# Expert-loop turnaround between jobs: scatter bank assignment, tensor and vector engine order around it, and removal of unused names

A Trainium2 kernel in raw Bass, reviewed for correctness before it was run.

## The reference

~~~python
import jax
import jax.numpy as jnp
from jax import lax
import numpy as np
D_MODEL = 1024
BATCH = 1
SEQ = 256
DEPTH = 2
D_GROUP = D_MODEL // 4
HEAD_DIM = 64
N_GROUP_HEADS = D_GROUP // HEAD_DIM
RWKV_LORA_DECAY = 64
RWKV_LORA_AAA = 64
RWKV_LORA_GATE = 128
RWKV_LN_EPS = 64e-5
DILATED_PATTERNS = ((128, 1), (512, 4), (2048, 16))
MLA_Q_RANK = D_MODEL // 4
MLA_KV_RANK = D_MODEL // 8
MLA_NOPE_DIM = 64
MLA_ROPE_DIM = 32
MLA_V_DIM = D_GROUP // N_GROUP_HEADS
HGRN_CHUNK = 16
D_FF = 2816
N_EXPERTS = 8
TOP_K = 2
D_FF_EXPERT = 3584
ROPE_THETA = 10000.0
RMS_EPS = 1e-6
ATTN_BLOCK = 128
NEG_INF = -1e30
RWKV_COLS = (D_GROUP, D_GROUP, D_GROUP, RWKV_LORA_DECAY, RWKV_LORA_AAA, RWKV_LORA_GATE)
N_RWKV_COLS = sum(RWKV_COLS)
N_DIL_COLS = 3 * D_GROUP
MLA_COLS = (MLA_Q_RANK, MLA_KV_RANK, MLA_ROPE_DIM)
N_MLA_COLS = sum(MLA_COLS)
N_HGRN_COLS = 4 * D_GROUP
MIXER_COLS = (N_RWKV_COLS, N_DIL_COLS, N_MLA_COLS, N_HGRN_COLS)
N_IN_COLS = sum(MIXER_COLS)
N_DENSE_LAYERS = (DEPTH + 1) // 2
N_MOE_LAYERS = DEPTH // 2
kernel_name = 'hybrid_rwkv7_dilated_mla_hgrn2_moe'
def split_cols(a, sizes):
    out, start = [], 0
    for s in sizes:
        out.append(a[..., start:start + s])
        start += s
    return out
def rms_norm(x, w):
    xf = x.astype(jnp.float32)
    y = xf * lax.rsqrt(jnp.mean(xf * xf, axis=-1, keepdims=True) + RMS_EPS)
    return (y * w).astype(x.dtype)
def rope_tables(positions, dim):
    inv_freq = 1.0 / (ROPE_THETA ** (jnp.arange(0, dim, 2, dtype=jnp.float32) / dim))
    ang = positions.astype(jnp.float32)[..., None] * inv_freq
    return jnp.cos(ang), jnp.sin(ang)
def apply_rope(x, cos, sin):
    half = x.shape[-1] // 2
    x1 = x[..., :half].astype(jnp.float32)
    x2 = x[..., half:].astype(jnp.float32)
    c, s = cos[:, None], sin[:, None]
    return jnp.concatenate([x1 * c - x2 * s, x2 * c + x1 * s], axis=-1).astype(x.dtype)
def to_heads(t, n_heads):
    b, s, _ = t.shape
    return t.reshape(b, s, n_heads, -1).transpose(0, 2, 1, 3)
def token_shift(a, mu):
    prev = jnp.pad(a, ((0, 0), (1, 0), (0, 0)))[:, :-1]
    return a + (prev - a) * mu
def rwkv7_time_mix(cols, mu, w0, w2, a0, a2, g2, k_k, k_a, r_k, ln_w, ln_b):
    b_, t_, _ = cols.shape
    h_, n_ = N_GROUP_HEADS, HEAD_DIM
    r, k, v, xw, xa, xg = split_cols(token_shift(cols, mu), RWKV_COLS)
    w = -jax.nn.softplus(-(w0 + jnp.tanh(xw) @ w2).astype(jnp.float32)) - 0.5
    decay = jnp.exp(-jnp.exp(w))
    a = jax.nn.sigmoid((a0 + xa @ a2).astype(jnp.float32))
    g = (jax.nn.sigmoid(xg) @ g2).astype(jnp.float32)
    heads = lambda t: t.reshape(b_, t_, h_, n_)
    kk = heads((k * k_k).astype(jnp.float32))
    kk = kk / jnp.maximum(jnp.sqrt(jnp.sum(kk * kk, axis=-1, keepdims=True)), 1e-12)
    k = k.astype(jnp.float32) * (1.0 + (a - 1.0) * k_a)
    r_h, k_h, v_h = heads(r.astype(jnp.float32)), heads(k), heads(v.astype(jnp.float32))
    w_h, a_h = heads(decay), heads(a)
    def step(state, inp):
        r_t, w_t, k_t, v_t, kk_t, a_t = inp
        s_kk = jnp.einsum('bhvk,bhk->bhv', state, kk_t)
        state = (state * w_t[:, :, None, :]
                 - s_kk[..., None] * (kk_t * a_t)[:, :, None, :]
                 + v_t[..., None] * k_t[:, :, None, :])
        return state, jnp.einsum('bhvk,bhk->bhv', state, r_t)
    xs = tuple(jnp.moveaxis(t, 1, 0) for t in (r_h, w_h, k_h, v_h, kk, a_h))
    s0 = jnp.zeros((b_, h_, n_, n_), jnp.float32)
    _, y = lax.scan(step, s0, xs)
    y = jnp.moveaxis(y, 0, 1)
    mean = jnp.mean(y, axis=-1, keepdims=True)
    var = jnp.mean((y - mean) ** 2, axis=-1, keepdims=True)
    y = ((y - mean) * lax.rsqrt(var + RWKV_LN_EPS)).reshape(b_, t_, D_GROUP) * ln_w + ln_b
    bonus = jnp.sum(r_h * k_h * r_k.reshape(h_, n_), axis=-1, keepdims=True) * v_h
    y = y + bonus.reshape(b_, t_, D_GROUP)
    return (y * g).astype(cols.dtype)
def banded_causal_attention(q, k, v, span):
    *lead, l_, hd = q.shape
    blk = span
    nb = -(-l_ // blk)
    pad = nb * blk - l_
    padw = [(0, 0)] * len(lead) + [(0, pad), (0, 0)]
    q, k, v = (jnp.pad(t, padw).reshape(*lead, nb, blk, hd) for t in (q, k, v))
    def with_prev(t):
        prev = jnp.concatenate([jnp.zeros_like(t[..., :1, :, :]), t[..., :-1, :, :]], axis=-3)
        return jnp.concatenate([prev, t], axis=-2)
    kb, vb = with_prev(k), with_prev(v).astype(jnp.float32)
    s = jnp.einsum('...qd,...kd->...qk', q, kb).astype(jnp.float32) * (hd ** -0.5)
    dist = (jnp.arange(blk)[:, None] + blk) - jnp.arange(2 * blk)[None, :]
    in_band = (dist >= 0) & (dist <= span)
    after_start = (jnp.arange(nb)[:, None, None] > 0) | (jnp.arange(2 * blk)[None, None, :] >= blk)
    s = jnp.where(in_band & after_start, s, NEG_INF)
    m = jnp.max(s, axis=-1, keepdims=True)
    p = jnp.exp(s - m)
    den = jnp.sum(p, axis=-1, keepdims=True)
    o = jnp.einsum('...qk,...kd->...qd', p, vb) / den
    lse = (m + jnp.log(den))[..., 0]
    o = o.reshape(*lead, nb * blk, hd)[..., :l_, :]
    lse = lse.reshape(*lead, nb * blk)[..., :l_]
    return o, lse
def dilated_attention(q, k, v):
    b_, h_, t_, hd = q.shape
    outs, lses = [], []
    for window, dil in DILATED_PATTERNS:
        l_ = t_ // dil
        def fold(a):
            return a.reshape(b_, h_, l_, dil, hd).swapaxes(2, 3)
        o, lse = banded_causal_attention(fold(q), fold(k), fold(v), window // dil)
        outs.append(o.swapaxes(2, 3).reshape(b_, h_, t_, hd))
        lses.append(lse.swapaxes(2, 3).reshape(b_, h_, t_))
    weights = jax.nn.softmax(jnp.stack(lses), axis=0)
    return jnp.sum(weights[..., None] * jnp.stack(outs), axis=0)
def blocked_causal_attention(q, k, v):
    b_, h_, t_, dq = q.shape
    nb = t_ // ATTN_BLOCK
    qb = jnp.moveaxis(q.reshape(b_, h_, nb, ATTN_BLOCK, dq), 2, 0)
    vf = v.astype(jnp.float32)
    kpos = jnp.arange(t_)
    scale = dq ** -0.5
    def attend(args):
        q_blk, blk_idx = args
        s = jnp.einsum('bhqd,bhkd->bhqk', q_blk, k).astype(jnp.float32) * scale
        qpos = blk_idx * ATTN_BLOCK + jnp.arange(ATTN_BLOCK)
        s = jnp.where(kpos[None, :] <= qpos[:, None], s, NEG_INF)
        return jnp.einsum('bhqk,bhkd->bhqd', jax.nn.softmax(s, axis=-1), vf)
    o = lax.map(attend, (qb, jnp.arange(nb)))
    return jnp.moveaxis(o, 0, 2).reshape(b_, h_, t_, v.shape[-1])
def mla_attention(cols, q_norm, w_uq, kv_norm, w_ukv, cos_r, sin_r):
    b_, t_, _ = cols.shape
    h_ = N_GROUP_HEADS
    c_q, c_kv, k_rope = split_cols(cols, MLA_COLS)
    q = to_heads(rms_norm(c_q, q_norm) @ w_uq, h_)
    kv = to_heads(rms_norm(c_kv, kv_norm) @ w_ukv, h_)
    q_nope, q_rope = q[..., :MLA_NOPE_DIM], q[..., MLA_NOPE_DIM:]
    k_nope, v = kv[..., :MLA_NOPE_DIM], kv[..., MLA_NOPE_DIM:]
    q_rope = apply_rope(q_rope, cos_r, sin_r)
    k_rope = apply_rope(k_rope[:, None], cos_r, sin_r)
    qf = jnp.concatenate([q_nope, q_rope], axis=-1)
    kf = jnp.concatenate([k_nope, jnp.broadcast_to(k_rope, (b_, h_, t_, MLA_ROPE_DIM))], axis=-1)
    o = blocked_causal_attention(qf, kf, v)
    return o.transpose(0, 2, 1, 3).reshape(b_, t_, h_ * MLA_V_DIM).astype(cols.dtype)
def gated_linear_recurrence_chunked(q, k, v, log_f):
    b_, h_, t_, dk = q.shape
    dv = v.shape[-1]
    c_ = HGRN_CHUNK
    n_ = t_ // c_
    q, k, v, log_f = (t.reshape(b_, h_, n_, c_, t.shape[-1]) for t in (q, k, v, log_f))
    b = jnp.cumsum(log_f, axis=3)
    b_end = b[:, :, :, c_ - 1:]
    causal = jnp.tril(jnp.ones((c_, c_), dtype=bool))[:, :, None]
    diff = b[:, :, :, :, None, :] - b[:, :, :, None, :, :]
    intra_decay = jnp.exp(jnp.where(causal, diff, NEG_INF))
    scores = jnp.einsum('bhnck,bhnsk,bhncsk->bhncs', q, k, intra_decay)
    o_intra = jnp.einsum('bhncs,bhnsv->bhncv', scores, v)
    chunk_update = jnp.einsum('bhnsk,bhnsv->bhnkv', k * jnp.exp(b_end - b), v)
    chunk_decay = jnp.exp(b_end[:, :, :, 0])
    def step(state, inp):
        upd, dec = inp
        return state * dec[..., None] + upd, state
    s0 = jnp.zeros((b_, h_, dk, dv), q.dtype)
    _, s_start = lax.scan(step, s0, (jnp.moveaxis(chunk_update, 2, 0), jnp.moveaxis(chunk_decay, 2, 0)))
    o_inter = jnp.einsum('bhnck,nbhkv->bhncv', q * jnp.exp(b), s_start)
    return (o_intra + o_inter).reshape(b_, h_, t_, dv)
def hgrn2_mixer(cols, lower_bound, g_norm):
    b_, t_, _ = cols.shape
    h_, n_ = N_GROUP_HEADS, HEAD_DIM
    q, f, i, g = split_cols(cols, (D_GROUP,) * 4)
    heads = lambda t: to_heads(t, h_).astype(jnp.float32)
    z = heads(f)
    lb = lower_bound.astype(jnp.float32).reshape(h_, n_)[:, None, :]
    forget = lb + (1.0 - lb) * jax.nn.sigmoid(z)
    log_f = jnp.log(forget)
    k = 1.0 - forget
    o = gated_linear_recurrence_chunked(heads(jax.nn.silu(q)), k, heads(i), log_f)
    o = o * lax.rsqrt(jnp.mean(o * o, axis=-1, keepdims=True) + RMS_EPS)
    o = o.transpose(0, 2, 1, 3).reshape(b_, t_, D_GROUP) * g_norm
    return (o * jax.nn.silu(g)).astype(cols.dtype)
def swiglu(h, w1, w3, w2):
    return (jax.nn.silu(h @ w1) * (h @ w3)) @ w2
def moe_swiglu(h, w_router, w1, w3, w2):
    logits = (h @ w_router).astype(jnp.float32)
    top_v, top_i = lax.top_k(logits, TOP_K)
    gates = jax.nn.softmax(top_v, axis=-1)
    combine = jnp.sum(jax.nn.one_hot(top_i, N_EXPERTS, dtype=jnp.float32) * gates[..., None], axis=-2)
    out = jnp.zeros_like(h)
    for e in range(N_EXPERTS):
        out = out + combine[..., e:e + 1].astype(h.dtype) * swiglu(h, w1[e], w3[e], w2[e])
    return out
def setup_inputs(seed: int = 0) -> dict:
    key = jax.random.key(seed)
    keys = jax.random.split(key, 40)
    counter = [0]
    def nxt():
        kk = keys[counter[0]]
        counter[0] += 1
        return kk
    def nrm(shape, scale):
        return scale * jax.random.normal(nxt(), shape, jnp.float32)
    def gain(shape):
        return 1.0 + 0.02 * jax.random.normal(nxt(), shape, jnp.float32)
    x = nrm((BATCH, SEQ, D_MODEL), 1.0)
    positions = (jax.random.randint(nxt(), (BATCH, 1), 0, SEQ, dtype=jnp.int32)
                 + jnp.arange(SEQ, dtype=jnp.int32)[None, :])
    return {
        'x': x,
        'positions': positions,
        'mix_norm': gain((DEPTH, D_MODEL)),
        'w_in': nrm((DEPTH, D_MODEL, N_IN_COLS), D_MODEL ** -0.5),
        'w_out': nrm((DEPTH, D_MODEL, D_MODEL), D_MODEL ** -0.5),
        'rwkv_mu': jax.random.uniform(nxt(), (DEPTH, N_RWKV_COLS), jnp.float32),
        'rwkv_w0': nrm((DEPTH, D_GROUP), 0.5) - 1.0,
        'rwkv_w2': nrm((DEPTH, RWKV_LORA_DECAY, D_GROUP), 0.5 * RWKV_LORA_DECAY ** -0.5),
        'rwkv_a0': nrm((DEPTH, D_GROUP), 0.1),
        'rwkv_a2': nrm((DEPTH, RWKV_LORA_AAA, D_GROUP), RWKV_LORA_AAA ** -0.5),
        'rwkv_g2': nrm((DEPTH, RWKV_LORA_GATE, D_GROUP), RWKV_LORA_GATE ** -0.5),
        'rwkv_k_k': nrm((DEPTH, D_GROUP), 0.05) + 0.85,
        'rwkv_k_a': gain((DEPTH, D_GROUP)),
        'rwkv_r_k': nrm((DEPTH, D_GROUP), 0.1),
        'rwkv_ln_w': gain((DEPTH, D_GROUP)),
        'rwkv_ln_b': nrm((DEPTH, D_GROUP), 0.02),
        'mla_q_norm': gain((DEPTH, MLA_Q_RANK)),
        'mla_w_uq': nrm((DEPTH, MLA_Q_RANK, N_GROUP_HEADS * (MLA_NOPE_DIM + MLA_ROPE_DIM)), MLA_Q_RANK ** -0.5),
        'mla_kv_norm': gain((DEPTH, MLA_KV_RANK)),
        'mla_w_ukv': nrm((DEPTH, MLA_KV_RANK, N_GROUP_HEADS * (MLA_NOPE_DIM + MLA_V_DIM)), MLA_KV_RANK ** -0.5),
        'hgrn_lb_logits': nrm((DEPTH, D_GROUP), 1.0),
        'hgrn_g_norm': gain((DEPTH, D_GROUP)),
        'ffn_norm': gain((DEPTH, D_MODEL)),
        'ffn_w1': nrm((N_DENSE_LAYERS, D_MODEL, D_FF), D_MODEL ** -0.5),
        'ffn_w3': nrm((N_DENSE_LAYERS, D_MODEL, D_FF), D_MODEL ** -0.5),
        'ffn_w2': nrm((N_DENSE_LAYERS, D_FF, D_MODEL), D_FF ** -0.5),
        'moe_router': nrm((N_MOE_LAYERS, D_MODEL, N_EXPERTS), D_MODEL ** -0.5),
        'moe_w1': nrm((N_MOE_LAYERS, N_EXPERTS, D_MODEL, D_FF_EXPERT), D_MODEL ** -0.5),
        'moe_w3': nrm((N_MOE_LAYERS, N_EXPERTS, D_MODEL, D_FF_EXPERT), D_MODEL ** -0.5),
        'moe_w2': nrm((N_MOE_LAYERS, N_EXPERTS, D_FF_EXPERT, D_MODEL), D_FF_EXPERT ** -0.5),
        'final_norm': gain((D_MODEL,)),
    }
def reference(x, positions, mix_norm, w_in, w_out, rwkv_mu, rwkv_w0, rwkv_w2, rwkv_a0, rwkv_a2,
              rwkv_g2, rwkv_k_k, rwkv_k_a, rwkv_r_k, rwkv_ln_w, rwkv_ln_b, mla_q_norm, mla_w_uq,
              mla_kv_norm, mla_w_ukv, hgrn_lb_logits, hgrn_g_norm, ffn_norm, ffn_w1, ffn_w3, ffn_w2,
              moe_router, moe_w1, moe_w3, moe_w2, final_norm):
    b_, t_, _ = x.shape
    cos_d, sin_d = rope_tables(positions, HEAD_DIM)
    cos_m, sin_m = rope_tables(positions, MLA_ROPE_DIM)
    lb_sm = jax.nn.softmax(hgrn_lb_logits.astype(jnp.float32), axis=0)
    lower_bounds = jnp.cumsum(lb_sm, axis=0) - lb_sm[0]
    for layer in range(DEPTH):
        h = rms_norm(x, mix_norm[layer])
        c_rwkv, c_dil, c_mla, c_hgrn = split_cols(h @ w_in[layer], MIXER_COLS)
        y_a = rwkv7_time_mix(c_rwkv, rwkv_mu[layer], rwkv_w0[layer], rwkv_w2[layer], rwkv_a0[layer],
                             rwkv_a2[layer], rwkv_g2[layer], rwkv_k_k[layer], rwkv_k_a[layer],
                             rwkv_r_k[layer], rwkv_ln_w[layer], rwkv_ln_b[layer])
        q_d, k_d, v_d = (to_heads(t, N_GROUP_HEADS) for t in split_cols(c_dil, (D_GROUP,) * 3))
        y_b = dilated_attention(apply_rope(q_d, cos_d, sin_d), apply_rope(k_d, cos_d, sin_d), v_d)
        y_b = y_b.transpose(0, 2, 1, 3).reshape(b_, t_, D_GROUP).astype(x.dtype)
        y_c = mla_attention(c_mla, mla_q_norm[layer], mla_w_uq[layer], mla_kv_norm[layer],
                            mla_w_ukv[layer], cos_m, sin_m)
        y_d = hgrn2_mixer(c_hgrn, lower_bounds[layer], hgrn_g_norm[layer])
        x = x + jnp.concatenate([y_a, y_b, y_c, y_d], axis=-1) @ w_out[layer]
        h = rms_norm(x, ffn_norm[layer])
        if layer % 2 == 0:
            j = layer // 2
            x = x + swiglu(h, ffn_w1[j], ffn_w3[j], ffn_w2[j])
        else:
            j = layer // 2
            x = x + moe_swiglu(h, moe_router[j], moe_w1[j], moe_w3[j], moe_w2[j])
    return rms_norm(x, final_norm)
_drawn_inputs = setup_inputs
def setup_inputs(seed=0):
    import zlib
    import numpy as np
    out = dict(_drawn_inputs(seed))
    spreads = {}
    factors = {'rwkv_k_k': 42.177,
     'rwkv_ln_b': 10.634,
     'mla_q_norm': 3.992,
     'mla_kv_norm': 4.609,
     'hgrn_g_norm': 11.633,
     'final_norm': 21.464,
     'rwkv_a0': 2.845,
     'rwkv_k_a': 5.832,
     'rwkv_ln_w': 8.0,
     'ffn_norm': 3.291}
    for name, (base, spread) in spreads.items():
        noise = np.random.default_rng([zlib.crc32(name.encode()), seed]).standard_normal(out[name].shape)
        drawn = base * np.exp(spread * noise) if base else spread * noise
        out[name] = jnp.asarray(drawn.astype(out[name].dtype))
    for name, factor in factors.items():
        out[name] = (out[name] * factor).astype(out[name].dtype)
    return out
~~~

## The kernel before

This version passed the check below.

Parts that the change does not touch are left out, as marked.

~~~python
from contextlib import ExitStack
import numpy as np
import concourse.bass as bass
from concourse import mybir
F32 = mybir.dt.float32
F32R = mybir.dt.float32r
I32 = mybir.dt.int32
U32 = mybir.dt.uint32
BF16 = mybir.dt.bfloat16
ALU = mybir.AluOpType
ACT = mybir.ActivationFunctionType
AX = mybir.AxisListType
P = 128
D = 1024
T = 256
DEPTH = 2
KT = D // P
TT = T // P
G = D // 4
GT = G // P
HD = 64
NH = G // HD
NM = NH * TT
N_IN = 3232
UQ = 96
FF = 2816
FE = 3584
NE = 8
C = P
MAXJOBS = 16
RWKV_EPS = 64e-5
RMS_EPS = 1e-6
DECAY = float(np.exp(np.float32(-0.5)))
NEG = -1e30
ROUND = 1.5 * 2.0 ** 23
TURN = (6.28125, 0.0019340515136718750, 1.2556659146e-06)
LEVELS = 7
UNITS = [(0, 256, False), (256, 256, False), (512, 256, False), (768, 256, False),
         (2208, 256, False), (2464, 256, False), (2720, 256, True), (2976, 256, False),
         (1024, 256, False), (1280, 256, False), (1536, 256, True),
         (1792, 256, False), (2048, 160, False)]
NU = len(UNITS)
J_R, J_K, J_V, J_X, J_HQ, J_HF, J_HI, J_HG, J_DQ, J_DK, J_DV, J_CQ, J_CKV, J_KR = \
    0, 2, 4, 6, 8, 10, 12, 14, 16, 18, 20, 22, 24, 25
NO = 4
LU = NU + NO
RING_M = 4
SLOTS = 6
UP, DOWN = ((4, 5), (2, 3)), (1, 0)
PARAMS = [("mix_norm", 8), ("rwkv_mu", 8), ("rwkv_w0", 2), ("rwkv_a0", 2), ("rwkv_k_k", 2), ("rwkv_k_a", 2),
          ("rwkv_r_k", 2), ("rwkv_ln_w", 2), ("rwkv_ln_b", 2), ("mla_q_norm", 2), ("mla_kv_norm", 1),
          ("hgrn_g_norm", 2), ("hgrn_lb_logits", 2), ("ffn_norm", 8)]
PCOL, _at = {}, 0
for _name, _n in PARAMS:
    PCOL[_name] = (_at, _n)
    _at += DEPTH * _n
PCOL["final_norm"] = (_at, KT)
NPAR = _at + KT
CCOL, _at = {}, 0
for _name, _n in [("id", P), ("ones", P), ("blk", P), ("r64", P), ("r96", UQ), ("upi", P), ("ups", P),
                  ("lv", LEVELS * P), ("dil", 3 * P), ("caus", 3 * P), ("iota", P), ("f64", 1), ("f96", 1),
                  ("eps_rms", 1), ("eps_ln", 1), ("zero", 1)]:
    CCOL[_name] = (_at, _n)
    _at += _n
NCONST = _at
# ... lines 66 to 110 left out
def program(nc, A, out):
    ctx = ExitStack()
    with ctx:
        mixer = ExitStack()
        def sb(name, shape, dt=F32, where=ctx):
            return where.enter_context(nc.sbuf_tensor(name, shape, dt))
# ... lines 117 to 119 left out
        def sem(name):
            if name not in sems:
                sems[name] = ctx.enter_context(nc.semaphore(name))
# ... lines 123 to 172 left out
        SW, SA, CS, CP, KK, KM, WT, WI, GG, BN = range(10)
# ... lines 174 to 190 left out
        gate = sb("gate", [P, 2, T])
        yj = sb("yj", [P, D])
        sel = sb("sel", [P, TT, C])
        selg = sb("selg", [P, TT, C])
        selt = sb("selt", [P, TT, C])
        hit = sb("hit", [P, 2, TT, C])
        pgt = sb("pgt", [P, T])
        rt = sb("rt", [P, T])
        jt = sb("jt", [P, 2 * MAXJOBS], I32)
        idx = sb("idx", [P, 16], U32)
        bank = [ctx.enter_context(nc.psum_tensor(f"bank{i}", [P, 512], F32)) for i in range(8)]
# ... lines 202 to 213 left out
        CH_D, CH_E = FF // P, FE // P
        PAIRS_D, PAIRS_E = CH_D // 2, CH_E // 2
# ... lines 216 to 223 left out
            return settle
        SUMS = [7] * (2 * DEPTH) + [0]
        def wait(eng, name, n):
            if not isinstance(n, int) or n > 0:
                eng.wait_ge(sem(name), n)
        def parity(slot):
            return 0 if slot in (*UP[0], DOWN[0]) else 1
        def slot_of(slot):
            return ring[:, slot] if slot < RING_M else ring2[:, slot - RING_M]
        unit_loads = [len([u for u in range(LU) if u % RING_M == s]) if s < RING_M else 0 for s in range(SLOTS)]
        dense_loads = [(PAIRS_D + 1 - parity(s)) // 2 for s in range(SLOTS)]
        def before(phase, s):
            return [0, unit_loads[s], unit_loads[s] + dense_loads[s], 2 * unit_loads[s] + dense_loads[s]][phase]
        class Run:
            def __init__(self, pairs, moe, stages, items, before_pairs, loads):
                self.pairs, self.moe = pairs, moe
                self.stages, self.items, self.before_pairs = stages, items, before_pairs
                self.loads = loads
                self.parts = 1 if moe else 2
            def up(self, m, part):
                if isinstance(m, int) and m == 0:
                    return self.stages + part, part
                return self.stages + 3 * m - 1 + part, (2, 0)[part]
            def down(self, m, last=False):
                if last:
                    return self.stages + 3 * self.pairs - 1, 2
                return self.stages + 3 * m + 4, 1
            def load(self, slot, half_m):
                return 16 * (self.loads(slot) + half_m + 1)
            def item(self, m):
                return self.items + self.parts * m
            def last_split(self, slot):
                m = max(q for q in range(self.pairs) if q % 2 == parity(slot))
                return 1 + (self.down(m, m == self.pairs - 1)[0] if slot in DOWN else self.up(m, 1)[0])
        dense = Run(PAIRS_D, False, 0, 0, 0, lambda s: before(1, s))
        def job(j):
            return Run(PAIRS_E, True, 3 * PAIRS_D + 3 * PAIRS_E * j, 2 * PAIRS_D + PAIRS_E * j,
                       PAIRS_D + PAIRS_E * j, lambda s: before(3, s) + PAIRS_E // 2 * j)
        TURNS = 4
        def up_bank(run, par, item):
            return bank[par if run.moe else 6 * par + item]
        def pe_up(pe, run, m, par, part, before_last=None):
            stage, buf = run.up(m, part)
            pe.wait_ge(sem("w_split"), stage + 1)
            if part == 0:
                wait(pe, "gated", run.item(m - 1))
            w = [b[:, buf].rearrange("p (k n) -> p k n", n=2 * T) for b in (wh, wl)]
            for item in range(run.parts):
                for kind in range(1 if run.moe else 2):
                    for k in range(4):
                        for n, (a, b) in enumerate(((0, 0), (0, 1), (1, 0))):
                            x = (xh, xl)[a][:, 4 * part + k]
                            kw = {"start": part == kind == k == n == 0, "stop": part == 1 and k == 3 and n == 2,
                                  "skip_group_check": True}
                            if before_last and k == 3 and n == 2:
                                pe.wait_ge(sem(before_last[0]), before_last[1])
                            if run.moe:
                                ins = nc.tensor.matmul(up_bank(run, par, 0)[:], x[:, 0:C], w[b][:, k], **kw)
                            else:
                                at = kind * T + item * P
                                ins = nc.tensor.matmul(up_bank(run, par, item)[:, kind * T:(kind + 1) * T],
                                                       w[b][:, k, at:at + P], x, **kw)
            ins.then_inc(sem("stage_used"), 1)
        def pe_turn_gated(pe, run, m):
            if run.moe:
                pe.wait_ge(sem("gated"), run.item(m) + 1)
                pe.wait_ge(sem("g_split"), run.before_pairs + m)
                for a in range(2):
                    ins = nc.tensor.transpose(bank[TURNS][:, a * P:(a + 1) * P], gate[:, 0, a * P:(a + 1) * P], cst("id"))
                ins.then_inc(sem("g_turned"), 1)
        def pe_down(pe, run, m, last=False):
            stage, buf = run.down(m, last)
            pe.wait_ge(sem("w_split"), stage + 1)
            pe.wait_ge(sem("g_split"), run.before_pairs + m + 1)
            w = [b[:, buf].rearrange("p (a n) -> p a n", a=2) for b in (wh, wl)]
            for o in range(2 if run.moe else KT):
                for a in range(2):
                    for g, b in ((gh, 0), (gh, 1), (gl, 0)):
                        if run.moe:
                            ins = nc.tensor.matmul(bank[2 + o][:], g[:, a, 0:C], w[b][:, a, o * 512:(o + 1) * 512],
                                                   start=False, stop=False, skip_group_check=True)
                        else:
                            ins = nc.tensor.matmul(bank[2 + o // 2][:, o % 2 * T:(o % 2 + 1) * T],
                                                   w[b][:, a, o * P:(o + 1) * P], g[:, a],
                                                   start=False, stop=False, skip_group_check=True)
                if last and not run.moe and o % 2 and o < KT - 1:
                    ins.then_inc(sem("acc_ready"), 1)
            ins.then_inc(sem("stage_used"), 1)
        def pe_steps(pe, run):
            def step(m, par):
                pe_up(pe, run, m, par, 0)
                pe_turn_gated(pe, run, m - 1)
                pe_up(pe, run, m, par, 1)
                pe_down(pe, run, m - 1)
            n = run.pairs - 1
# ... lines 319 to 326 left out
        def split_high(act, stage, buf, src, split):
            wait(act, "stage_used", stage - 2)
            for slot, n in src[1]:
                act.wait_ge(sem(f"w_ready{slot}"), n)
            o = split(wh[:, buf])
            nc.scalar.activation(o, src[0], ACT.Copy).then_inc(sem("w_high"), 1)
# ... lines 333 to 355 left out
        def act_gated_high(act, run, m):
# ... lines 357 to 359 left out
            else:
                act.wait_ge(sem("gated"), run.item(m) + 2)
                o, i = gh[:], gate[:]
            prev = run.stages if isinstance(m, int) and m == 0 else run.down(m - 1)[0] + 1
            wait(act, "stage_used", prev)
            nc.scalar.activation(o, i, ACT.Copy).then_inc(sem("g_high"), 1)
# ... lines 366 to 386 left out
        def act_end_a(act, run):
# ... lines 388 to 390 left out
            act_silu(act, run, m, par)
        def dve_gate(dve, run, m, par):
            for item in range(run.parts):
                dve.wait_ge(sem("silu_done"), run.item(m) + item + 1)
# ... lines 395 to 404 left out
        def dve_start(dve, run):
            up, down = splitter(dve, split_low, run)
            up(1, 0, 1, 1)
            dve_gate(dve, run, 0, 0)
            down(0, 0, 0)
        def dve_steps(dve, run):
            up, down = splitter(dve, split_low, run)
            def step(m, half_m, half_next, par):
                dve_gated_low(dve, run, m - 1)
                up(m + 1, half_next, 1 - par, 0)
                dve_gate(dve, run, m, par)
                up(m + 1, half_next, 1 - par, 1)
                down(m, half_m, par)
            steps(dve, run, step)
        def dve_end_a(dve, run):
            m, par = run.pairs - 1, (run.pairs - 1) % 2
            dve_gated_low(dve, run, m - 1)
            splitter(dve, split_low, run)[1](m, m // 2, par, True)
            dve_gate(dve, run, m, par)
        def pe_ffn_dense(pe):
            zero_acc((2, 3, 4, 5))
            for part in range(2):
                pe.wait_ge(sem("x_split"), x_before(0, 2) + part + 1)
                pe_up(pe, dense, 0, 0, part)
            pe_steps(pe, dense)
            pe_down(pe, dense, PAIRS_D - 1, True)
# ... lines 431 to 463 left out
        def act_unit_split(act, layer, u, part):
            slot, n = u % RING_M, unit_columns(u)
            act.wait_ge(sem(f"w_ready{slot}"), 16 * (before(2 * layer, slot) + u // RING_M + 1))
            wait(act, ("half_used", "unit_used")[part], layer * LU + u)
            nc.scalar.activation(mh[:, part, :, 0:n], ring[:, slot, 4 * part:4 * part + 4, 0:n], ACT.Copy
# ... lines 469 to 474 left out
        def pe_unit_half(pe, layer, u, part, o, lhs_is_weight):
            pe.wait_ge(sem("unit_split"), 2 * (layer * LU + u) + part + 1)
            groups = unit_columns(u) // P if lhs_is_weight else TT
            for c in range(groups):
                for k in range(4):
                    for n, (a, b) in enumerate(((0, 0), (0, 1), (1, 0))):
                        x, w = (xh, xl)[a][:, 4 * part + k], (mh, ml)[b][:, part, k]
                        l, r = (w[:, c * P:(c + 1) * P], x) if lhs_is_weight else (x[:, c * P:(c + 1) * P], w)
                        ins = nc.tensor.matmul(o[:, c * T:(c + 1) * T], l, r, start=part == c == k == n == 0,
                                               stop=part == 1 and k == 3 and n == 2, skip_group_check=True)
            return ins
        rtc = {}
# ... lines 487 to 504 left out
            return wide[:].rearrange("p (a b) t -> p a (b t)", a=TT)
        def pe_moe(pe, mm, turn):
            pe.wait_ge(sem("router_in"), 16)
            for k in range(KT):
                pe.wait_ge(sem("hT_ready"), 3 * KT + k + 1)
                for tt in range(TT):
                    ins = nc.tensor.matmul(bank[6][:, tt * NE:(tt + 1) * NE], hT[:, k, tt * P:(tt + 1) * P], router[:, k],
                                           start=k == tt == 0, stop=k == KT - 1, skip_group_check=True)
            ins.then_inc(sem("logits_ready"), 1)
            for b in range(4):
                for k in range(2):
                    for tt in range(TT):
                        turn(bank[b][:, tt * T + k * P:tt * T + (k + 1) * P], hT[:, 2 * b + k, tt * P:(tt + 1) * P],
                             sig="h_turned" if k and tt else None)
            pe.wait_ge(sem("sel_ready"), 1)
            mm(bank[7][:, 0:NE], cst("ups"), R("sel", 0, NE))
            mm(bank[7][:, NE:2 * NE], cst("ups"), R("sel", NE, NE), True, False)
            mm(bank[7][:, NE:2 * NE], cst("ones"), R("sel", 0, NE), False, True)
            mm(bank[7][:, 2 * NE:3 * NE], cst("ones"), R("sel", 0, NE), True, False)
            mm(bank[7][:, 2 * NE:3 * NE], cst("ones"), R("sel", NE, NE), False, True, "pos_ready")
            pe.wait_ge(sem("h_copied"), 4)
            def gather(j):
                pe.wait_ge(sem("sel_built"), j + 1)
                for half in range(2):
                    for d in range(4):
                        for tt in range(TT):
                            k = 4 * half + d
                            mm(bank[5 + half][:, d * C:(d + 1) * C], hrows()[:, tt, k * P:(k + 1) * P], sel[:, tt],
                               tt == 0, tt == 1, "gathered" if d == 3 and tt else None)
            def turn_gates(j):
                pe.wait_ge(sem("selg_built"), j + 1)
                for tt in range(TT):
                    turn(bank[7][:, tt * P:(tt + 1) * P], selg[:, tt], sig="gates_turned" if tt else None)
            def scatter(j):
                pe.wait_ge(sem("gates_copied"), j + 1)
                pe.wait_ge(sem("acc_copied"), 2 * j + 2)
                for b in range(4):
                    for k in range(2):
                        dt = 2 * b + k
                        mm(bank[4 + b][:, k * T:(k + 1) * T], yj[:, dt * P:(dt + 1) * P], pgt[:],
                           sig="scattered" if k else None)
            last = PAIRS_E - 1
            gather(0)
            zero_acc((2, 3))
            run = job(0)
            pe.wait_ge(sem("x_split"), x_before(1, 2) + 2)
            pe_up(pe, run, 0, 0, 0)
            pe_up(pe, run, 0, 0, 1)
            pe_steps(pe, run)
            n_jobs = jobs_of(pe)
            with pe.Fori(1, n_jobs) as j:
                run, nxt = job(j - 1), job(j)
                pe_turn_gated(pe, run, last)
                gather(j)
                turn_gates(j - 1)
                pe_down(pe, run, last, True)
                pe.wait_ge(sem("x_split"), x_before(1, 2) + 2 * j + 2)
                pe_up(pe, nxt, 0, 0, 0)
                scatter(j - 1)
                zero_acc((2, 3))
                pe_up(pe, nxt, 0, 0, 1, ("scatter_added", 4 * j))
                pe_steps(pe, nxt)
            j = last_job(pe)
            run = job(j)
            pe_turn_gated(pe, run, last)
            turn_gates(j)
            pe_down(pe, run, last, True)
            scatter(j)
        def act_moe(act, copy, f, square):
            for b in range(4):
                act.wait_ge(sem("h_turned"), b + 1)
                copy(hrows()[:, :, b * T:(b + 1) * T], bank[b][:].rearrange("p (a t) -> p a t", a=TT), "h_copied")
            act.wait_ge(sem("gate_logit"), 1)
            f(R("e"), R("e"), ACT.Exp, "gate_exp")
            def gathered(j):
                for half in range(2):
                    act.wait_ge(sem("gathered"), 2 * j + half + 1)
                    nc.scalar.activation(xh[:, 4 * half:4 * half + 4, 0:C],
                                         bank[5 + half][:].rearrange("p (k c) -> p k c", c=C), ACT.Copy
                                         ).then_inc(sem("x_high"), 1)
            def gates(j):
                act.wait_ge(sem("gates_turned"), j + 1)
                nc.scalar.copy(pgt[:], bank[7][:, 0:T]).then_inc(sem("gates_copied"), 1)
            def acc(j):
                act.wait_ge(sem("stage_used"), job(j).down(0, True)[0] + 1)
                for half in range(2):
                    nc.scalar.copy(yj[:, half * 512:(half + 1) * 512], bank[2 + half][:]).then_inc(sem("acc_copied"), 1)
            last = PAIRS_E - 1
            gathered(0)
            act_start(act, job(0))
            act_steps(act, job(0))
            n_jobs = jobs_of(act)
            with act.Fori(1, n_jobs) as j:
                run, nxt = job(j - 1), job(j)
                up, down = act_split(act, nxt)
                act_end_a(act, run)
                up(0, 0, 0, 0)
                act_gated_high(act, run, last)
                up(0, 0, 0, 1)
                gathered(j)
                gates(j - 1)
                acc(j - 1)
                up(1, 0, 1, 0)
                act_start(act, nxt)
                act_steps(act, nxt)
            j = last_job(act)
            run = job(j)
# ... lines 612 to 615 left out
            for b in range(4):
                act.wait_ge(sem("scatter_added"), 4 * j + b + 1)
                square(2 * DEPTH, b)
        def dve_moe(dve, settle, tt_, ts, stt, recip):
# ... lines 620 to 625 left out
            settle(nc.vector.tensor_copy(R("idx"), idx[:]))
            for tt in range(TT):
                ts(R("oh1", tt * NE, NE), iota8, R("idx", tt * 8, 1), None, ALU.is_equal)
                ts(R("oh2", tt * NE, NE), iota8, R("idx", tt * 8 + 1, 1), None, ALU.is_equal)
                tt_(R("e", tt, 1), R("top", tt * 8 + 1, 1), R("top", tt * 8, 1), ALU.subtract,
                    "gate_logit" if tt else "dve_chain")
            tt_(R("sel"), R("oh1"), R("oh2"), ALU.add, "sel_ready")
            def gates():
                dve.wait_ge(sem("gate_exp"), 1)
                ts(choice("gate")[:, 0], R("e"), 1.0, None, ALU.add)
                recip(choice("gate")[:, 0], choice("gate")[:, 0])
                tt_(choice("gate")[:, 1], choice("gate")[:, 0], R("e"), ALU.mult, "gates_ready")
            dve.wait_ge(sem("pos_ready"), 1)
            pos, cnt = rtc["pos"][0], rtc["cnt"][0]
            assert cnt == pos + 2 * NE
            settle(nc.vector.tensor_copy(rt[:, pos:cnt + NE], bank[7][:, 0:3 * NE]))
            ts(R("blk", 0, 1), R("cnt", 0, 1), -1.0, None, ALU.is_gt)
            ts(R("blk", 1, NE - 1), R("cnt", 1, NE - 1), 0.0, None, ALU.is_gt)
            for b in range(1, -(-T // C)):
                stt(R("blk"), R("cnt"), float(b * C), R("blk"), ALU.is_gt, ALU.add)
            settle(nc.vector.tensor_tensor_scan(R("cum"), cst("ones")[:, 0:NE], R("blk"), 0.0, ALU.mult, ALU.add))
            tt_(R("start"), R("cum"), R("blk"), ALU.subtract)
            ts(R("start"), R("start"), float(C), None, ALU.mult)
            def by_tile(name):
                return R(name).rearrange("p (t e) -> p t e", e=NE)
            tt_(by_tile("pos"), by_tile("pos"), R("start").unsqueeze(1).broadcast_to([P, TT, NE]), ALU.add)
            for i, oh in enumerate(("oh1", "oh2")):
                tt_(R("tmp"), R(oh), R("pos"), ALU.mult)
                settle(nc.vector.tensor_reduce(choice("slot")[:, i], by_tile("tmp"), AX.X, ALU.add))
            def gathered(j):
                for half in range(2):
                    dve.wait_ge(sem("x_high"), x_before(1, 2) + 2 * j + half + 1)
                    hv = slice(4 * half, 4 * half + 4)
                    nc.vector.tensor_tensor(xl[:, hv, 0:C], bank[5 + half][:].rearrange("p (k c) -> p k c", c=C),
                                            xh[:, hv, 0:C].bitcast(F32), ALU.subtract).then_inc(sem("x_split"), 1)
            def scattered(j):
                for b in range(4):
                    dve.wait_ge(sem("scattered"), 4 * j + b + 1)
                    x = xT[:, 2 * b:2 * b + 2].rearrange("p a t -> p (a t)")
                    nc.vector.tensor_tensor(x, x, bank[4 + b][:], ALU.add).then_inc(sem("scatter_added"), 1)
                dve.wait_ge(sem("scatter_added"), 4 * j + 4)
            def compare_slots(j):
                wait(dve, "slots_compared", 3 * j)
                wait(dve, "selg_built", j)
                for i in range(2):
                    nc.vector.tensor_tensor(hit[:, i], cst("iota").unsqueeze(1).broadcast_to([P, TT, C]),
                                            choice("slot")[:, i].unsqueeze(2).broadcast_to([P, TT, C]), ALU.is_equal
                                            ).then_inc(sem("slots_compared"), 1)
                dve.wait_ge(sem("slots_compared"), 3 * j + 2)
                nc.vector.tensor_scalar(R("slot"), R("slot"), -float(C), None, ALU.add).then_inc(sem("slots_compared"), 1)
            last = PAIRS_E - 1
            compare_slots(0)
            gates()
            iota16 = cst("iota")[:, 0:MAXJOBS]
            ts(R("job", 0, MAXJOBS), iota16, R("cum", 0, 1), None, ALU.is_ge)
            for e in range(1, NE):
                stt(R("job", 0, MAXJOBS), iota16, R("cum", e, 1), R("job", 0, MAXJOBS), ALU.is_ge, ALU.add)
            settle(nc.vector.tensor_copy(R("job", MAXJOBS, 1), R("cum", NE - 1, 1)))
            ts(R("job", MAXJOBS + 1, 1), R("cum", NE - 1, 1), -1.0, None, ALU.add)
            settle(nc.vector.tensor_copy(jt[:, 0:MAXJOBS + 2], R("job")), "jobs_ready")
            gathered(0)
            dve_start(dve, job(0))
            compare_slots(1)
            dve_steps(dve, job(0))
            n_jobs = jobs_of(dve)
            with dve.Fori(1, n_jobs) as j:
                run, nxt = job(j - 1), job(j)
                up, down = splitter(dve, split_low, nxt)
                dve_end_a(dve, run)
                up(0, 0, 0, 0)
                dve_gated_low(dve, run, last)
                up(0, 0, 0, 1)
                gathered(j)
                up(1, 0, 1, 0)
                up(1, 0, 1, 1)
                scattered(j - 1)
                dve_gate(dve, nxt, 0, 0)
                down(0, 0, 0)
                compare_slots(j + 1)
                dve_steps(dve, nxt)
            j = last_job(dve)
            run = job(j)
            dve_end_a(dve, run)
            dve_gated_low(dve, run, last)
            scattered(j)
        def pool_moe(pool):
            def job_matrices(j):
                pool.wait_ge(sem("slots_compared"), 3 * j + 2)
                wait(pool, "gathered", 2 * j)
                nc.gpsimd.tensor_tensor(sel[:], hit[:, 0], hit[:, 1], ALU.add).then_inc(sem("sel_built"), 1)
                wait(pool, "gates_turned", j)
                if isinstance(j, int):
                    pool.wait_ge(sem("gates_ready"), 1)
                for i in range(2):
                    nc.gpsimd.tensor_tensor((selg, selt)[i][:], hit[:, i],
                                            choice("gate")[:, i].unsqueeze(2).broadcast_to([P, TT, C]), ALU.mult
                                            ).then_inc(sem("gates_chain"), 1)
                pool.wait_ge(sem("gates_chain"), 2 * j + 2)
                nc.gpsimd.tensor_tensor(selg[:], selg[:], selt[:], ALU.add).then_inc(sem("selg_built"), 1)
            job_matrices(0)
            n_jobs = jobs_of(pool)
            with pool.Fori(1, n_jobs) as j:
                job_matrices(j)
        @block.sync
        def _(sp):
            def load(slot, dst, src):
                sp.dma_start(dst, src).then_inc(sem(f"w_ready{slot}"), 16)
            def columns(slot, w, at, n):
                load(slot, ring[:, slot, :, 0:n], w[:, at:at + n].rearrange("(k p) n -> p k n", p=P))
            def mixer_unit(layer, u):
                if u < NU:
                    columns(u % RING_M, A["w_in"][layer], UNITS[u][0], UNITS[u][1])
                else:
                    columns(u % RING_M, A["w_out"][layer], (u - NU) * T, T)
            def rows(slot, w, at):
                load(slot, ring[:, slot].rearrange("p (a b) t -> p a (b t)", a=2),
                     w[at:at + 2 * P, :].rearrange("(a p) d -> p a d", p=P))
            def sp_ffn(run, w1, w3, w2, row13, row2, after_mixer):
                def free(slot, first, n):
                    if first and after_mixer:
                        last = last_unit(slot) if slot < RING_M else NU
                        sp.wait_ge(sem("unit_used"), (after_mixer - 1) * LU + last + 1)
# ... lines 748 to 798 left out
        def _(pool):
# ... lines 800 to 813 left out
            for layer in range(DEPTH):
# ... lines 815 to 832 left out
                for l in range(LEVELS + 1):
# ... lines 834 to 837 left out
                        continue
                    half = n // 2
                    nb = GT * T // n
                    qo = hq[:, old].rearrange("p (b h i) -> p b h i", h=2, i=half)
                    qn = hq[:, new].rearrange("p (b h i) -> p b h i", h=2, i=half)
                    ko = hk[:, old].rearrange("p (b h i) -> p b h i", h=2, i=half)
                    kn = hk[:, new].rearrange("p (b h i) -> p b h i", h=2, i=half)
                    ev = ends.rearrange("p (b h) -> p b h", h=2)
                    if l >= 2:
                        pool.wait_ge(sem("hgrn_scored"), layer * 16 + 2 * l)
                    else:
                        pool.wait_ge(sem("hgrn_scored"), layer * 16 + 2)
                    nxt = hend[:, GT * T - 2 * nb:GT * T - nb]
                    e1 = ev[:, :, 0:1].broadcast_to([P, nb, half])
                    e2 = ev[:, :, 1:2].broadcast_to([P, nb, half])
                    settle(nc.gpsimd.tensor_tensor(qn[:, :, 1], qo[:, :, 1], e1, ALU.mult))
                    settle(nc.gpsimd.tensor_copy(qn[:, :, 0], qo[:, :, 0]))
                    settle(nc.gpsimd.tensor_tensor(kn[:, :, 0], ko[:, :, 0], e2, ALU.mult))
                    settle(nc.gpsimd.tensor_tensor(nxt, ev[:, :, 0], ev[:, :, 1], ALU.mult))
                    settle(nc.gpsimd.tensor_copy(kn[:, :, 1], ko[:, :, 1]), "hgrn_level")
                    ends = nxt
                pool.wait_ge(sem("chunk_masked"), 4 * layer + 1)
                for l in range(1, LEVELS):
                    for half in range(2):
                        if l > 1:
                            pool.wait_ge(sem("mx_ready"), 12 * layer + 2 * (l - 2) + half + 1)
                        hv = slice(4 * half, 4 * half + 4)
                        settle(nc.gpsimd.tensor_tensor(mtm[:, hv], atm[:, hv], over(lvl(l), 4), ALU.mult), "level_masked")
            pool_moe(pool)
        @block.tensor
        def _(pe):
            def mm(o, l, r, start=True, stop=True, sig=None):
                ins = nc.tensor.matmul(o, l, r, start=start, stop=stop)
                if sig:
                    ins.then_inc(sem(sig), 1)
            def turn(o, i, rows=P, sig=None):
                ins = nc.tensor.transpose(o, i, cst("id")[0:rows, 0:rows])
                if sig:
                    ins.then_inc(sem(sig), 1)
            def w_wait(slot, n):
                pe.wait_ge(sem(f"w_ready{slot}"), 16 * n)
            def norm_part(n, q):
                pe.wait_ge(sem("sq_ready"), NO * n + q + 1)
                for k in (2 * q, 2 * q + 1):
                    mm(bank[SUMS[n]][:, 0:T], cst("ones"), wide[:, k], k == 0, k == KT - 1,
                       "ss_ready" if k == KT - 1 else None)
            def norm(n):
                for q in range(NO):
                    norm_part(n, q)
            pe.wait_ge(sem("x_in"), 32)
            xr = proj[:, 0:KT].rearrange("p (a b) t -> p a (b t)", a=TT)
            for b in range(4):
                for k in range(2):
                    for tt in range(TT):
                        turn(bank[b][:, k * T + tt * P:k * T + (tt + 1) * P],
                             xr[:, tt, (2 * b + k) * P:(2 * b + k + 1) * P],
                             sig="x_turned" if k == 1 and tt == TT - 1 else None)
            pe.wait_ge(sem("const_in"), 16)
            def unit(layer, u):
                slot, b = u % RING_M, u % 2
                _, cols, token_major = UNITS[u]
                if u >= 2:
                    pe.wait_ge(sem("unit_copied"), layer * NU + u - 1)
                for part in range(2):
                    if u == 0:
                        pe.wait_ge(sem("x_split"), x_before(layer, 0) + part + 1)
                    ins = pe_unit_half(pe, layer, u, part, bank[b], not token_major)
                    if part == 0:
                        ins.then_inc(sem("half_used"), 1)
                if u == NU - 1:
                    for k in range(KT):
                        ins = nc.tensor.matmul(bank[b][HD:UQ, T:2 * T], ring[:, slot, k, P:cols], hT[:, k],
                                               start=k == 0, stop=k == KT - 1)
                ins.then_inc(sem("unit_used"), 1)
            def rows(h):
                lo = HD * (h % 2)
                return lo, lo + HD, h // 2
            def mat(h, c):
                return 4 * (h % 2) + 2 * (h // 2) + c
            for layer in range(DEPTH):
# ... lines 918 to 972 left out
                for c in range(TT):
                    for j in range(GT):
                        turn(bank[2][:, c * G + j * P:c * G + (j + 1) * P], sh[:, J_V + j, c * P:(c + 1) * P],
                             sig="tok_turned" if c and j else None)
                pe.wait_ge(sem("chunks_ready"), nth(1))
                for i, a in enumerate((bet, kha)):
                    for j in range(GT):
                        turn(bank[3][:, i * G + j * P:i * G + (j + 1) * P], a[:, j, 0:P],
                             sig="tok_turned" if i and j else None)
                for n, (a, b, bk) in enumerate(((bet, kap, 4), (kha, kap, 6), (bet, rha, 4), (kha, rha, 6))):
                    if n == 3:
# ... lines 984 to 1009 left out
                def mla_step(step):
                    if step == 1:
# ... lines 1012 to 1014 left out
                        for h in range(NH):
                            for k in range(2):
                                mm(bank[h // 2][0:UQ, h % 2 * T:(h % 2 + 1) * T], wuq[:, k, h * UQ:(h + 1) * UQ],
                                   proj[:, J_CQ + k], k == 0, k == 1, "mlaq_ready" if k and h % 2 else None)
                    if step == 2:
                        for half in range(2):
# ... lines 1021 to 1039 left out
                for l in range(1, LEVELS):
# ... lines 1041 to 1047 left out
                    for half in range(2):
                        pe.wait_ge(sem("pin_ready"), nth(2 * (LEVELS - 1), 2 * (l - 1) + half))
                        if l == 1 and half == 0:
                            pe.wait_ge(sem("chunk_masked"), nth(4, 3))
                        pe.wait_ge(sem("xit_ready"), nth(2 * LEVELS, 2 * (l - 1) + half))
# ... lines 1053 to 1060 left out
                SCORES, TURNED, ATTENDED = (0, 1, 7), (6, 3), (5, 4)
# ... lines 1062 to 1122 left out
                for h in range(NH):
                    lo, hi, j = rows(h)
                    for c in range(TT):
# ... lines 1126 to 1129 left out
                        mm(o, vtok[:, c, h * HD:(h + 1) * HD], dtm[:, mat(h, c)], False, True,
                           "y_ready" if c and h == NH - 1 else None)
                pe.wait_ge(sem("ysb_ready"), nth(1))
                mm(bank[2][:], cst("blk"), ysb[:].rearrange("p a t -> p (a t)"), sig="mean_ready")
# ... lines 1134 to 1157 left out
            for k in range(KT):
                pe.wait_ge(sem("hT_ready"), 2 * DEPTH * KT + k + 1)
                for tt in range(TT):
                    turn(bank[k // 2][:, tt * T + k % 2 * P:tt * T + (k % 2 + 1) * P], hT[:, k, tt * P:(tt + 1) * P],
                         sig="out_turned" if k % 2 and tt else None)
        @block.scalar
        def _(act):
            settle = own(act, "act_chain")
            def f(o, i, func, sig="act_chain", scale=1.0, bias=None, accum=None):
                if bias is None and func != ACT.Copy:
                    bias = cst("zero", o.shape[0])
                kw = {"scale": scale}
# ... lines 1170 to 1200 left out
            for layer in range(DEPTH):
# ... lines 1202 to 1249 left out
                for u in range(9, NU):
                    unit(u)
                    if layer == 0 and u == 9:
                        for i in range(4):
                            act.wait_ge(sem("angle_ready"), i + 1)
# ... lines 1255 to 1612 left out
NAMES = ["x", "positions", "w_in", "w_out", "rwkv_w2", "rwkv_a2", "rwkv_g2", "mla_w_uq", "mla_w_ukv", "ffn_w1", "ffn_w3",
# ... lines 1614 to 1617 left out
def kernel(**inputs):
# ... lines 1619 to 1624 left out
    aps = {n[3:]: nc.dram_tensor(n, a.shape, mybir.dt.from_np(a.dtype), kind="ExternalInput").ap()
           for n, a in arrays.items()}
    out = nc.dram_tensor("out", (1, T, D), F32, kind="ExternalOutput").ap()
# ... lines 1628 to 1631 left out
~~~

## The change

The change takes the scatter of the previous expert job off the critical path of the next job. Scatter results go to banks 2, 3, 5 and 6 through a `SCATTER` table, leaving the gate-transpose banks 4 and 7 alone. The tensor engine finishes both halves of the next job's first up-projection before it scatters, and the vector engine gates that pair before it adds the scattered rows. A partial wait on `scatter_added` protects banks 2 and 3 before they are cleared as accumulators, and the old wait inside `pe_up` is dropped along with unused names.

~~~diff
--- before.py
+++ after.py
@@ -20,9 +20,8 @@
 GT = G // P
 HD = 64
 NH = G // HD
 NM = NH * TT
-N_IN = 3232
 UQ = 96
 FF = 2816
 FE = 3584
 NE = 8
@@ -259,11 +258,12 @@
         def job(j):
             return Run(PAIRS_E, True, 3 * PAIRS_D + 3 * PAIRS_E * j, 2 * PAIRS_D + PAIRS_E * j,
                        PAIRS_D + PAIRS_E * j, lambda s: before(3, s) + PAIRS_E // 2 * j)
         TURNS = 4
+        SCATTER = (2, 3, 5, 6)
         def up_bank(run, par, item):
             return bank[par if run.moe else 6 * par + item]
-        def pe_up(pe, run, m, par, part, before_last=None):
+        def pe_up(pe, run, m, par, part):
             stage, buf = run.up(m, part)
             pe.wait_ge(sem("w_split"), stage + 1)
             if part == 0:
                 wait(pe, "gated", run.item(m - 1))
@@ -274,10 +274,8 @@
                         for n, (a, b) in enumerate(((0, 0), (0, 1), (1, 0))):
                             x = (xh, xl)[a][:, 4 * part + k]
                             kw = {"start": part == kind == k == n == 0, "stop": part == 1 and k == 3 and n == 2,
                                   "skip_group_check": True}
-                            if before_last and k == 3 and n == 2:
-                                pe.wait_ge(sem(before_last[0]), before_last[1])
                             if run.moe:
                                 ins = nc.tensor.matmul(up_bank(run, par, 0)[:], x[:, 0:C], w[b][:, k], **kw)
                             else:
                                 at = kind * T + item * P
@@ -540,9 +538,9 @@
                 pe.wait_ge(sem("acc_copied"), 2 * j + 2)
                 for b in range(4):
                     for k in range(2):
                         dt = 2 * b + k
-                        mm(bank[4 + b][:, k * T:(k + 1) * T], yj[:, dt * P:(dt + 1) * P], pgt[:],
+                        mm(bank[SCATTER[b]][:, k * T:(k + 1) * T], yj[:, dt * P:(dt + 1) * P], pgt[:],
                            sig="scattered" if k else None)
             last = PAIRS_E - 1
             gather(0)
             zero_acc((2, 3))
@@ -559,11 +557,12 @@
                 turn_gates(j - 1)
                 pe_down(pe, run, last, True)
                 pe.wait_ge(sem("x_split"), x_before(1, 2) + 2 * j + 2)
                 pe_up(pe, nxt, 0, 0, 0)
+                pe_up(pe, nxt, 0, 0, 1)
                 scatter(j - 1)
+                pe.wait_ge(sem("scatter_added"), 4 * (j - 1) + 2)
                 zero_acc((2, 3))
-                pe_up(pe, nxt, 0, 0, 1, ("scatter_added", 4 * j))
                 pe_steps(pe, nxt)
             j = last_job(pe)
             run = job(j)
             pe_turn_gated(pe, run, last)
@@ -661,9 +660,9 @@
             def scattered(j):
                 for b in range(4):
                     dve.wait_ge(sem("scattered"), 4 * j + b + 1)
                     x = xT[:, 2 * b:2 * b + 2].rearrange("p a t -> p (a t)")
-                    nc.vector.tensor_tensor(x, x, bank[4 + b][:], ALU.add).then_inc(sem("scatter_added"), 1)
+                    nc.vector.tensor_tensor(x, x, bank[SCATTER[b]][:], ALU.add).then_inc(sem("scatter_added"), 1)
                 dve.wait_ge(sem("scatter_added"), 4 * j + 4)
             def compare_slots(j):
                 wait(dve, "slots_compared", 3 * j)
                 wait(dve, "selg_built", j)
@@ -697,10 +696,10 @@
                 up(0, 0, 0, 1)
                 gathered(j)
                 up(1, 0, 1, 0)
                 up(1, 0, 1, 1)
+                dve_gate(dve, nxt, 0, 0)
                 scattered(j - 1)
-                dve_gate(dve, nxt, 0, 0)
                 down(0, 0, 0)
                 compare_slots(j + 1)
                 dve_steps(dve, nxt)
             j = last_job(dve)
@@ -873,10 +872,8 @@
             def turn(o, i, rows=P, sig=None):
                 ins = nc.tensor.transpose(o, i, cst("id")[0:rows, 0:rows])
                 if sig:
                     ins.then_inc(sem(sig), 1)
-            def w_wait(slot, n):
-                pe.wait_ge(sem(f"w_ready{slot}"), 16 * n)
             def norm_part(n, q):
                 pe.wait_ge(sem("sq_ready"), NO * n + q + 1)
                 for k in (2 * q, 2 * q + 1):
                     mm(bank[SUMS[n]][:, 0:T], cst("ones"), wide[:, k], k == 0, k == KT - 1,
~~~

## The check

The check is the build for the chip, then a run in the instruction-level simulator with its race detector on. The run must end, and the outputs must be finite and agree with the reference within bounds. The ways it can end:

A. it passes
B. a data race: two accesses to the same memory (SBUF, PSUM or DRAM) that nothing orders, a PSUM bank conflict among them
C. a semaphore race: a wait that different increments can meet, or an increment or clear that is not ordered with a wait and can change what the wait sees
D. deadlock or hang: instructions wait on each other for ever, whether the build finds the cycle, the simulator stops, or the run times out
E. NaN or inf turns up in an output or on the way
F. wrong values: finite, but they differ from the reference by more than the check allows
G. a read of memory that was never written or still holds another tile's data, or an access out of bounds
H. the build refuses the kernel: no space, an operand or instruction that the hardware rules do not allow, or a check of the builder such as low-precision accumulation
I. the chip stops the program with an error

## The review, before the run

**Banks 2 and 3, which deserve the least trust.** They now serve as both accumulator and scatter target.
- Before the scatter, ACT reads them in `acc(j-1)`. `scatter(j-1)` waits `acc_copied` at 2(j-1)+2 = 2j, so both copies are done.
- DVE then reads them for b = 0 and 1, after `scattered` reaches 4(j-1)+1 and 4(j-1)+2.
- `zero_acc((2, 3))` comes after `pe.wait_ge(sem("scatter_added"), 4 * (j - 1) + 2)`. Only DVE increments this semaphore, in the order b = 0..3, and the previous trip ended at exactly 4(j-1). The value +2 therefore means banks 2 and 3 have been read. For j = 1 the wait is 2, which is right.
- The first `pe_down` of the next job comes after `zero_acc` in PE order.

**Banks 5 and 6.** `gather(j)` writes them; ACT and then DVE read them.
- PE waits `x_split` at `x_before(1, 2) + 2 * j + 2` before `pe_up`, hence before the scatter. DVE's subtraction waits `x_high`, so ACT's read is covered too.
- The next writer is `gather(j+1)`. `scattered(j-1)` ends with a DVE wait on `scatter_added` at 4j, and only then does `down(0, 0, 0)` raise `w_split`. PE needs that value for `pe_down` of pair 0, long before `gather(j+1)`. Dropping the old 4j wait leaves no hole.

**Bank 4.** The scatter no longer uses it. `pe_turn_gated` of pair 0 is ordered behind the old readers by `g_split`.

**Bank 7.** Only the gate transposes use it in the loop. `scatter(j-1)` waits `gates_copied` at j before PE reaches `turn_gates(j)`.

**Bank 0.** Both halves of pair 0 accumulate here, and the scatter between jobs does not touch it. The wait on `gated` at `item(-1)` covers pair 12, the last pair of parity 0 among 14.

**Deadlock from the new order.** DVE now blocks on `silu_done` before it can run `scattered(j-1)`.
- That silu needs PE's two `pe_up` calls, which now precede the scatter. They need stages 0 and 1 of `w_split` and the gathered x, all produced earlier in DVE order.
- ACT runs `gathered`, `gates` and `acc` before `act_start`. None of these waits for the scatter.
- Stage 3 needs buffer 0 back, which `pe_up` part 0 releases.
- PE's wait for two adds needs DVE past `dve_gate`, which does not need anything after that wait.
- With the old wait left inside part 1, this DVE order would have been a cycle. The change removes that wait.

**Reused SBUF tiles.**
- `gate` is rewritten only after `dve_gated_low(dve, run, last)`, so the transposes of the last pair are done.
- `yj` and `pgt` are next written after `stage_used` and `gates_turned` counts that PE raises after the scatter.
- `xh` and `xl` stay put until `gather(j+1)`.

**Accumulation flags.** Scatter matmuls start and stop their own groups, and banks 2 and 3 were last written with `stop=False`. The dense layer already leaves banks 2 to 5 in that state before the next mixer writes them. As the Trainium skill's PSUM page says, a starting matmul clears the bits of the whole bank, on the quadrants it writes, without clearing data. The second scatter half therefore does not harm the first, and this pattern is the same as in the old banks. `zero_acc` itself is not shown, but it already had to reset used banks.

**Tail.** The last `scatter(j)` uses banks 2, 3, 5 and 6 after PE's `x_split` wait for that job. The final transposes into banks 2 and 3 wait `hT_ready`, which follows the final norm and so all the adds. The PE writer and the DVE reader both index `SCATTER[b]`, so each pair of d-tiles meets its own rows of `xT`. Numerics are unchanged.

**Names.** `N_IN`, `w_wait` and `before_last` are gone. No visible line uses them; hidden use is a small risk.

Chances: A 91%, B 3%, C 1%, D 2%, E 0.5%, F 1%, G 0.5%, H 1%, I 0%.

Forecast: A.

## The result

The version passed the check.

## Which parts matter

Each of these was run through the same check:

- the change without its part at lines 665 to 665 (from `nc.vector.tensor_tensor(x, x, bank[4 + b][:], ALU.add).then_inc(sem("s`) of the kernel before: failed with a data race ("PsumBankConflict: PSUM bank conflict (core 0): DVE READ(bank5) and the earlier PE WRITE(bank5) both use PSUM bank 5, partitions 0-31, and nothing orders them: the earlier instruction is PE instruction #4673 and engine DVE is only synchronized with PE instructions through #4671. Two engines may not access one 2048-byte PSUM bank within the same 32-partition quadrant at the same time, reads included and whether or not their bytes overlap (here partitions 0-127 on PE and 0-127 on DVE): the bank is one single-ported RAM per partition and the hardware does no")
- the change without its part at lines 701 to 878 (from `scattered(j - 1)`) of the kernel before: passed the check

## Why

The version passed, so the race detector found no unordered overlap in this run. Two partial runs test two of those places, and the rest is read from the code.

**Writer and reader must name the same bank.** PE writes `bank[SCATTER[b]]` and DVE adds `bank[SCATTER[b]]`, with one `scattered` increment per b after its second matmul. The first partial run left DVE on `bank[4 + b]`.
- For b = 1, DVE then reads bank 5 after it has waited only for PE's b = 1 matmuls.
- PE's next two matmuls, b = 2, write `SCATTER[2]`, which is bank 5.
- The tool's message fits this pair: DVE reads bank 5, the PE write is #4673, and DVE is "only synchronized with PE instructions through #4671". A gap of two fits the two b = 2 matmuls, if each matmul call counts as one instruction.
- The wait on `scattered` orders DVE behind the b it names, so it covers PE's writes up to that b and none of the later ones.
- For b = 0 the old index reads bank 4, which the new scatter never writes, so that read makes no such conflict.

**Banks 2 and 3 hold the accumulator, then the scatter, then the accumulator again.**
- The first handover is `pe.wait_ge(sem("acc_copied"), 2 * j + 2)` inside `scatter`. It holds the scatter until ACT has copied both halves to `yj`.
- The second is `pe.wait_ge(sem("scatter_added"), 4 * (j - 1) + 2)` before `zero_acc((2, 3))`. DVE adds four times per job in the order of b, and `SCATTER` lists 2 and 3 first. Two adds therefore mean that both banks have been read.
- A table such as (5, 6, 2, 3) with the same wait would let PE clear banks that DVE still reads. The same holds for bank 3 with +1 in place of +2. Neither was run.

**Banks 5 and 6.** PE waits `x_split` at `x_before(1, 2) + 2 * j + 2` before the first `pe_up`, so ACT and DVE have finished with the gathered rows before the scatter overwrites them. The next gather is held back through DVE order. `scattered(j - 1)` ends with a wait for 4(j-1)+4 adds and comes before `down(0, 0, 0)`, whose split PE needs for `pe_down` of pair 0. This replaces the removed full wait in `pe_up`.

**No cycle.** In code order PE runs both parts of `pe_up`, the scatter, the wait for two adds, then `pe_steps`. DVE runs `dve_gate(dve, nxt, 0, 0)`, `scattered(j - 1)`, `down(0, 0, 0)`. The gate needs silu, and silu needs the two `pe_up` parts, which come before the scatter, and ACT's earlier steps, none of whose printed waits in the loop needs this scatter. PE's wait needs the adds, which come after the gate, and the gate needs nothing behind that wait.

The second partial run kept the old DVE order, with `scattered(j - 1)` first, and the helper `w_wait`, which no printed line calls; it passed. As far as this check shows, the DVE swap is therefore not needed for correctness in this PE order. Moving part 1 while keeping its old wait would have put a wait for 4j adds ahead of the scatter that feeds them, which is a deadlock under either DVE order (not run).

**Not settled.** Neither the new wait nor the PE reordering was taken out alone. The body of `zero_acc` and part of the tail's ACT code are left out above. The number of jobs the loop ran is not shown, and no run above gives a time.

## On a chip

The Trainium skill's PSUM page says that the chip does not arbitrate when two engines meet in one bank and quadrant: it raises an error and can corrupt data, so on a chip the reuse of banks 2, 3, 5 and 6 rests on the kernel's waits and each engine's order, of which the printed part is traced here. The simulator run covers the job count its inputs produced, and nothing shown tells about other routings or whether the new order is faster.

## The review in hindsight

The forecast was right. A step that carries much of it, though no run took that wait out alone, is the count on `scatter_added`: the previous trip ends at 4(j-1), adds go in the order of b, and `SCATTER` puts banks 2 and 3 first, so +2 is exactly enough. The remark that the PE writer and the DVE reader "both index `SCATTER[b]`" is the point that the first partial run bears on: the review tied it to the right rows of `xT`, and leaving one side behind ended in a bank conflict.

One sentence is narrower than the code. "With the old wait left inside part 1, this DVE order would have been a cycle" ties the danger to the DVE order. That holds for the old PE order, where part 1 follows the scatter. In the new PE order part 1 precedes the scatter, so the old wait would block PE whichever way DVE is ordered. The partial run with the old DVE order, which had no such wait, passed, so the swap there was not needed to pass this check. This did not affect the verdict.

## What to carry to other kernels

When a buffer is moved to other PSUM banks, change the writer's and the reader's bank index together: a wait that still counts correctly can guard the wrong bank, as the partial run's conflict on bank 5 shows. When a full wait is cut to a partial count, check that the order of the increments matches the order of the banks about to be reused, and find what now orders the banks the shorter wait no longer covers. When work is reordered on two engines, trace each engine's order against the other's waits; one of the swaps may turn out not to matter for correctness, as the DVE swap did here.
